# A change to a kernel

A Trainium2 kernel in Tile. Each change is traced through the code before it is run; then its result is given, and at the end why.

## The inputs

From the reference program:

~~~python
D_MODEL = 1024
BATCH = 1
SEQ = 1024
DEPTH = 1
DEC_BATCH = 1
DEC_SEQ = 64
PAST_LEN = 512
CHUNK = 64
Q_BLOCK = 128
NORM_EPS = 1e-6
SSM_D_INNER = 2 * D_MODEL
SSM_HEAD_DIM = 64
SSM_HEADS = SSM_D_INNER // SSM_HEAD_DIM
SSM_GROUPS = 4
SSM_HEADS_PER_GROUP = SSM_HEADS // SSM_GROUPS
SSM_D_STATE = 128
SSM_CONV = 4
SSM_CONV_DIM = SSM_D_INNER + 2 * SSM_GROUPS * SSM_D_STATE
DT_MIN = 1e-3
DT_MAX = 1e-1
ATT_HEADS = 8
ATT_HEAD_DIM = 64
ATT_QK_WIDTH = 2 * ATT_HEADS * ATT_HEAD_DIM
ATT_V_WIDTH = ATT_HEADS * 2 * ATT_HEAD_DIM
ROPE_THETA = 500000.0
ROT_DIM = ATT_HEAD_DIM // 4
D_FF = 2816
FFN_CONV = 3
IN_SIZES = (SSM_D_INNER, SSM_CONV_DIM, SSM_HEADS, ATT_QK_WIDTH, ATT_QK_WIDTH, ATT_V_WIDTH, D_MODEL, D_MODEL)
IN_WIDTH = sum(IN_SIZES)
kernel_name = "hybrid_ssd_diffattn_convffn_stream_step"
~~~

The reference program's inputs, by name, type and shape:

~~~text
x_prompt: float32 [1, 1024, 1024]
x_sample: float32 [1, 64, 1024]
cache_k: float32 [1, 1, 512, 16, 64]
cache_v: float32 [1, 1, 512, 8, 128]
state_ssm: float32 [1, 1, 32, 64, 128]
state_ssm_conv: float32 [1, 1, 3, 3072]
state_ffn_conv: float32 [1, 1, 2, 2816]
norm_mix_w: float32 [1, 1024]
w_in: float32 [1, 1024, 10272]
ssm_conv_w: float32 [1, 4, 3072]
ssm_conv_b: float32 [1, 3072]
ssm_dt_bias: float32 [1, 32]
ssm_a_log: float32 [1, 32]
ssm_d: float32 [1, 32]
ssm_norm_w: float32 [1, 2048]
q_norm_w: float32 [1, 64]
k_norm_w: float32 [1, 64]
lambda_q1: float32 [1, 64]
lambda_k1: float32 [1, 64]
lambda_q2: float32 [1, 64]
lambda_k2: float32 [1, 64]
subln_w: float32 [1, 128]
w_branch_ssm: float32 [1, 2048, 1024]
w_branch_attn: float32 [1, 1024, 1024]
w_out: float32 [1, 1024, 1024]
norm_ffn_w: float32 [1, 1024]
w_up: float32 [1, 1024, 5632]
ffn_conv_w: float32 [1, 3, 2816]
ffn_conv_b: float32 [1, 2816]
w_down: float32 [1, 2816, 1024]
~~~

## The kernel

This version passes the check below. Parts that the changes do not touch are left out, as marked.

~~~python
import math
from itertools import chain
from contextlib import ExitStack
import concourse.bass as bass
import concourse.tile as tile
from concourse import mybir
from concourse._compat import with_exitstack
F32 = mybir.dt.float32
R32 = mybir.dt.float32r
AF = mybir.ActivationFunctionType
ALU = mybir.AluOpType
AX = mybir.AxisListType
PSUM = bass.MemoryType.PSUM
DRAM = bass.MemoryType.DRAM
P = 128
D = 1024
KT = D // P
TP, TS = 1024, 64
T = TP + TS
PAST = 512
WIDE = ((0, 384), (384, 384), (768, 320))
EPS = 1e-6
LAMBDA_INIT = 0.8 - 0.6 * math.exp(0.0)
NEG = -1.0e30
DFF = 2816
FT = DFF // P
NORM = (128, 256, 192, 192, 192, 128)
LN_EXP = "natural_log_exp_and_others"
DOWN = (8, 6, 8)
QW = T // 4
ROWS = dict(fa=4, fb=4, fu=4, fs=2, fp=3, fh=2)
PARTS = ("b11", "t2", "b21", "t3", "t1", "t4", "b22")
FPADW = 2 + TP + 2 + TS
FCONVW = FPADW - 2
CONV_TILES = 24
B_Q, B_K, B_V, B_Z, B_X, B_G = 0, 8, 16, 20, 36, 60
WMAX = 4 * (256 + 16)
ATT_ORDER = (7, 0, 6, 1, 5, 2, 8, 4, 3)
BG = 8
TURNS = ((0, 1), (2,), (3,), (4,), (5,), (6, 7))
QR = 10
QSQ = 1
BF = 3
NXR = 4
NSQ = 3
QUICK = 400
AT = 4
AHEAD_IN = 100
AHEAD = 100
ZR = 3
LAST = 200
ATT_STEPS = 1.9
SCAN_STEPS = 1.5
BRANCH_AT = 4
def group(g):
    return 16 + g, 20 + g, *range(4 * g, 4 * g + 4)
ORDER = (("g", (15, 14)), ("z", range(4)), ("c", group(0)), ("g", range(13, 7, -1)), ("c", group(1)), ("c", group(2)),
         ("z", range(4, 8)), ("c", group(3)), ("z", range(8, 16)), ("g", range(7, 1, -1)))
O_MIX, O_FFN, O_CW, O_CB, O_SN, O_D = 0, 8, 16, 112, 136, 152
O_QN, O_KN, O_FW, O_FB, O_CS = 168, 176, 184, 250, 272
O_FS, O_DTB, O_AL, O_SUB, O_LAM = 344, 388, 420, 452, 580
N_PRM = 836
@with_exitstack
def hybrid_layer(ctx: ExitStack, tc: tile.TileContext, xT, prm, cst, rope, wvd, win, wbs, wba, wout, wup, wdn,
                 ckT, cv, st0, yT, kT, v, ssm, conv, ffn):
    nc = tc.nc
    V, S, G, PE = nc.vector, nc.scalar, nc.gpsimd, nc.tensor
    act = S.activation
    load = nc.sync.dma_start
    dram = ctx.enter_context(tc.tile_pool(name="dram", bufs=1, space=DRAM))
    cp = ctx.enter_context(tc.tile_pool(name="cp", bufs=1))
    def scratch(name, shape, dt=F32):
        return dram.tile(shape, dt, name=name, tag=name)
    q_st, k_st = (scratch(n, [2 * D, T]) for n in ("q_st", "k_st"))
    c_st = scratch("c_st", [2 * D, PAST])
    m_sc, n_sc = scratch("m_sc", [D, T]), scratch("n_sc", [D, T])
# ... lines 77 to 82 left out
    par = cp.tile([P, N_PRM], F32, name="par")
    con = cp.tile([P, 4 * P], F32, name="con")
    ident, ones, tri, blk = (con[:, i * P : (i + 1) * P] for i in range(4))
    eps_t = cp.tile([P, 1], F32, name="eps_t")
    V.memset(eps_t, EPS)
    def col(o):
        return par[:, o : o + 1]
    pm = ctx.enter_context(tc.tile_pool(name="pm", bufs=2, space=PSUM))
    more, at_bank = (None, 0), 0
    def acc(w):
        nonlocal at_bank
        pool, n = more
        at_bank = (at_bank + 1) % (n + 2)
        pool, tag = (pool, "mx") if at_bank < n else (pm, "mm")
        t = pool.tile([P, 512], F32, name=tag, tag=tag)
        return t[:, :w]
    wp = tc.alloc_tile_pool(name="wp", bufs=1, side="right")
    xn_pool = tc.alloc_tile_pool(name="xn", bufs=1, side="right")
    def rows_by_part(name):
        return [[xn_pool.tile([P, KT, w], R32, name=f"{name}_{u}{x}", tag=f"{u}{x}") for u in ("hi", "lo")]
                for x, (c, w) in enumerate(WIDE)]
    xn = rows_by_part("xn")
    extra, turn, ahead, quick = None, 0, AHEAD_IN, QUICK
    def weights(block, k, m, pool=None):
        nonlocal turn
        if pool is None:
            turn = (turn + 1) % 3
        p, b = (pool, 1) if pool is not None else (extra, 1) if extra is not None and turn == 0 else (wp, 2)
        w = p.tile([P, WMAX], F32, name="w_f", tag="w_f", bufs=b)
        hi = p.tile([P, WMAX], R32, name="w_hi", tag="w_hi", bufs=b)
        lo = p.tile([P, WMAX], R32, name="w_lo", tag="w_lo", bufs=b)
        w, hi, lo = (t[:, : k * m].rearrange("p (k m) -> p k m", k=k) for t in (w, hi, lo))
        with tc.high_priority(ahead):
            load(out=w, in_=block.rearrange("p (k m) -> p k m", k=k))
            S.copy(hi, w)
            V.tensor_tensor(out=lo, in0=w, in1=hi, op=ALU.subtract)
        return hi, lo
    def product(ps, terms):
        n = len(terms)
        for i, (a_hi, a_lo, b_hi, b_lo) in enumerate(terms):
            PE.matmul(ps, a_hi, b_hi, start=i == 0, stop=False)
            PE.matmul(ps, a_hi, b_lo, start=False, stop=False)
            PE.matmul(ps, a_lo, b_hi, start=False, stop=i == n - 1)
    def project(block, evac):
        w_hi, w_lo = weights(block, KT, P)
        for (c, w), (hi, lo) in zip(WIDE, xn):
            ps = acc(w)
            product(ps, [(w_hi[:, k], w_lo[:, k], hi[:, k], lo[:, k]) for k in range(KT)])
            with tc.high_priority(quick or ahead):
                evac(ps, c, w)
            yield
    def branch(stage, side, src, wts, gates, adds, out):
        parts = rows_by_part("b")
        for (c, w), (hi, lo) in zip(WIDE, parts):
            for k in range(8):
                if stage is None:
                    for u, t in enumerate((hi, lo)):
                        load(out=t[:, k].bitcast(F32), in_=src[D * u + P * k : D * u + P * (k + 1), c : c + w])
                else:
                    t = stage()[:, :w]
                    load(out=t, in_=src[P * k : P * (k + 1), c : c + w])
                    S.copy(hi[:, k], t)
                    V.tensor_tensor(out=lo[:, k], in0=t, in1=hi[:, k], op=ALU.subtract)
        for ms in TURNS:
            wt = [weights(wts[m], KT, P) for m in ms]
            for (c, w), (hi, lo) in zip(WIDE, parts):
                for m, (w_hi, w_lo) in zip(ms, wt):
                    beside = []
                    for d, r0 in ([(g_sc, gates)] if gates is not None else []) + [(d, 0) for d in adds]:
                        t = side()[:, :w]
                        load(out=t, in_=d[r0 + P * m : r0 + P * (m + 1), c : c + w])
                        beside.append(t)
                    to = beside[0] if beside else side()[:, :w]
                    ps = acc(w)
                    product(ps, [(w_hi[:, k], w_lo[:, k], hi[:, k], lo[:, k]) for k in range(KT)])
                    with tc.high_priority(ahead):
                        if not beside:
                            S.copy(to, ps)
                        elif not adds:
                            V.scalar_tensor_tensor(to, to, 1.0, ps, ALU.add, ALU.mult)
                        else:
                            V.tensor_tensor(out=beside[1], in0=beside[1], in1=ps, op=ALU.add)
                    if adds:
                        V.scalar_tensor_tensor(to, to, 1.0, beside[1], ALU.add, ALU.mult)
                        V.tensor_tensor(out=to, in0=to, in1=beside[2], op=ALU.add)
                    out(m, c, to)
                    yield
    def store(dst):
        return lambda m, c, t: load(out=dst[P * m : P * (m + 1), c : c + t.shape[1]], in_=t)
    def run(gen):
        for _ in gen:
            pass
    def rstd_of(pool, out, mean, w, tag, scale=1.0, top=384, t=None):
        t = t or [pool.tile([P, top], F32, name=f"{tag}{i}", tag=f"{tag}{i}") for i in range(2)]
        u, r = (x[: out.shape[0], :w] for x in t)
        act(u, mean, AF.Ln, bias=eps_t[: out.shape[0]], scale=scale)
        act(r, u, AF.Exp, scale=-0.5)
        act(u, r, AF.Square, scale=math.sqrt(0.5 * scale))
        V.scalar_tensor_tensor(u, mean, EPS / scale, u, ALU.add, ALU.mult)
        V.scalar_tensor_tensor(out, u, -1.5, r, ALU.add, ALU.mult)
    dq = tc.alloc_tile_pool(name="dq", bufs=1)
    nacum, decs = (dq.tile([P, 9, 32], F32, name=n) for n in ("nacum", "decs"))
    dtt = dq.tile([P, 2, 9, 32], F32, name="dtt")
    dt_tok, dtw = dtt[:, 0], dtt[:, 1]
    conv_o = dq.tile([P, CONV_TILES, 6], F32, name="conv_o")
    s1 = ExitStack()
    ps1 = s1.enter_context(tc.tile_pool(name="ps1", bufs=1, space=PSUM))
    more = s1.enter_context(tc.tile_pool(name="psx", bufs=3, space=PSUM)), 3
    def stat(w):
        t = ps1.tile([P, 512], F32, name="st", tag="st", bufs=3)
        return t[:, :w]
    st = tc.alloc_tile_pool(name="st", bufs=1, side="right")
    extra = tc.alloc_tile_pool(name="wx1", bufs=1, side="right")
    first = tc.alloc_tile_pool(name="wx0", bufs=1, side="right")
    with tc.tile_pool(name="nx", bufs=1) as nx:
        S.preload_act_table_set(LN_EXP)
        c = 0
        for x, w in enumerate(NORM):
            xc = nx.tile([P, KT, max(NORM)], F32, name="xc", tag="xc", bufs=3)
            ps = stat(w)
            for k in range(KT):
                load(out=xc[:, k, :w], in_=xT[:, k, c : c + w])
                if x == 0 and k == 3:
                    load(out=con, in_=cst)
            if x == 0:
                load(out=par, in_=prm)
                for a, b, by in ((O_MIX, O_CW, -1.0), (O_CW, O_SN, 0.5), (O_SN, O_D, -0.5), (O_QN, O_FW, -1.0)):
                    V.tensor_scalar_mul(par[:, a:b], par[:, a:b], by)
            for k in range(KT):
                sq = nx.tile([P, max(NORM)], F32, name="nsq", tag="nsq", bufs=NSQ)
                if k % 2:
                    (G if x else V).tensor_tensor(out=sq[:, :w], in0=xc[:, k, :w], in1=xc[:, k, :w], op=ALU.mult)
                else:
                    act(sq[:, :w], xc[:, k, :w], AF.Square)
                PE.matmul(ps, ones, sq[:, :w], start=k == 0, stop=k == KT - 1)
            rs = nx.tile([P, max(NORM)], F32, name="nrs", tag="nrs", bufs=2)
            rstd_of(nx, rs[:, :w], ps, w, "nn", 1.0 / D, max(NORM))
            for k in range(KT):
                xr = nx.tile([P, max(NORM)], F32, name="nxr", tag="nxr", bufs=NXR)
                (G if k % 3 == 2 else V).tensor_tensor(out=xr[:, :w], in0=xc[:, k, :w], in1=rs[:, :w], op=ALU.mult)
                hi, lo = (t[:, k, c % 384 : c % 384 + w] for t in xn[c // 384])
                act(hi, xr[:, :w], AF.Copy, scale=col(O_MIX + k))
                V.scalar_tensor_tensor(lo, xr[:, :w], col(O_MIX + k), hi, ALU.mult, ALU.subtract)
            c += w
    def staged(name):
        return st.tile([P, 384], F32, name=name, tag="zr", bufs=ZR)
    def values(f, dt=None, pools=(None, None)):
        m = 256 if dt is None else 272
        w2 = [weights(win[B_V + 2 * f - 4 + u] if dt is None else wvd[2 * f + u], 4, m, pools[u]) for u in range(2)]
        for i in range(9):
            n = min(P, T - i * P)
            ps = acc(m)[:n]
            hi, lo = (t[:, :, P * (i % 3) : P * (i % 3) + n] for t in xn[i // 3])
            product(ps, [(hi[:, k], lo[:, k],
                          w2[k // 4][0][:, k % 4], w2[k // 4][1][:, k % 4]) for k in range(KT)])
            vo = staged("vo")[:, :256]
            with tc.high_priority(quick or ahead):
                S.copy(vo[:n], ps[:, :256])
                if dt is not None:
                    V.tensor_tensor(out=dt[:n, i, 16 * f : 16 * f + 16], in0=ps[:, 256:],
                                    in1=par[:n, O_DTB + 16 * f : O_DTB + 16 * f + 16], op=ALU.add)
            load(out=v[P * i : P * i + n, 256 * f : 256 * (f + 1)], in_=vo[:n])
            yield
    V.memset(dtw[TS:, 8], 0.0)
    two = [values(0, dtw), values(1, dtw, (extra, first))]
    for _ in range(9):
        for u in two:
            next(u)
    quick = None
    first.release()
    with tc.tile_pool(name="qk", bufs=1) as qk:
        rp = qk.tile([P, 2, T], F32, name="rp")
        load(out=rp, in_=rope)
        wq8 = qk.tile([P, 8], F32, name="wq8")
        V.tensor_scalar_mul(wq8, par[:, O_QN : O_QN + 8], 0.125)
        def row(name, w=T):
            t = qk.tile([P, T], F32, name=name, tag="qr", bufs=QR)
            return t[:, :w]
        def split_out(src, j, n, to):
            hi = qk.tile([P, T], R32, name="qh", tag="qh", bufs=2)[:, :n]
            lo = qk.tile([P, T], R32, name="ql", tag="ql", bufs=2)[:, :n]
            S.copy(hi, src)
            V.tensor_tensor(out=lo, in0=src, in1=hi, op=ALU.subtract)
            for u, t in enumerate((hi, lo)):
                load(out=to[D * u + P * j : D * u + P * (j + 1), :], in_=t.bitcast(F32))
        def heads(blk0, wcol, to, plain):
            ss = row("ss")
            rows = [row("qr") for _ in range(KT)]
            def block(j):
                r = rows[j]
                def evac(ps, c, w):
                    S.copy(r[:, c : c + w], ps)
                    if j == 0:
                        act(ss[:, c : c + w], ps, AF.Square)
                    else:
                        sq = qk.tile([P, 384], F32, name="qsq", tag="qsq", bufs=QSQ)
                        act(sq[:, :w], ps, AF.Square)
                        V.tensor_tensor(out=ss[:, c : c + w], in0=ss[:, c : c + w], in1=sq[:, :w], op=ALU.add)
                return project(win[blk0 + j], evac)
            tiles = [block(j) for j in range(KT)]
            run(chain(*tiles))
            rs = qk.tile([P, T], F32, name="qrs", tag="qrs")
            for c, w in WIDE:
                ps = stat(w)
                PE.matmul(ps, blk, ss[:, c : c + w], start=True, stop=True)
                rstd_of(qk, rs[:, c : c + w], ps, w, "qn", 1.0 / 64)
            def finish(j):
                if plain is not None:
                    load(out=plain[P * j : P * (j + 1), :], in_=rows[j])
                split_out(rows[j], j, T, to)
            for j in range(2, KT):
                V.scalar_tensor_tensor(rows[j], rows[j], wcol(j), rs, ALU.mult, ALU.mult)
                finish(j)
            for j in range(2):
                V.scalar_tensor_tensor(rows[j], rows[j], wcol(j), rs, ALU.mult, ALU.mult)
            for c in (0, T // 2):
                cs = slice(c, c + T // 2)
                t1 = qk.tile([P, T // 2], F32, name="t1", tag="t1")
                t2 = qk.tile([P, T // 2], F32, name="t2", tag="t2")
                x1, x2, co, si = rows[0][:, cs], rows[1][:, cs], rp[:, 0, cs], rp[:, 1, cs]
                V.tensor_tensor(out=t1, in0=x2, in1=si, op=ALU.mult)
                V.tensor_tensor(out=t2, in0=x1, in1=si, op=ALU.mult)
                V.tensor_tensor(out=x1, in0=x1, in1=co, op=ALU.mult)
                V.tensor_tensor(out=x1, in0=x1, in1=t1, op=ALU.subtract)
                V.tensor_tensor(out=x2, in0=x2, in1=co, op=ALU.mult)
                V.tensor_tensor(out=x2, in0=x2, in1=t2, op=ALU.add)
            for j in range(2):
                finish(j)
        def steps():
            small = lambda n: qk.tile([P, 9, 32], F32, name=n, tag=n)
            da, e, t, t2 = (small(n) for n in ("da", "de", "dt", "dt2"))
            u = dtw
            act(e, u, AF.Abs)
            act(e, e, AF.Exp, scale=-1.0)
            V.tensor_scalar_add(t, e, 2.0)
            V.reciprocal(t, t)
            V.tensor_tensor(out=t, in0=t, in1=e, op=ALU.mult)
            V.tensor_tensor(out=t2, in0=t, in1=t, op=ALU.mult)
            V.tensor_scalar(e, t2, 1.0 / 17, None, ALU.mult)
            for n in (15, 13, 11, 9, 7, 5, 3):
                V.scalar_tensor_tensor(e, e, 1.0 / n, t2, ALU.add, ALU.mult)
            V.scalar_tensor_tensor(e, e, 1.0, t, ALU.add, ALU.mult)
            V.tensor_scalar_max(u, u, 0.0)
            V.scalar_tensor_tensor(dt_tok, e, 2.0, u, ALU.mult, ALU.add)
            an = qk.tile([P, 32], F32, name="an")
            act(an, par[:, O_AL : O_AL + 32], AF.Exp)
            V.scalar_tensor_tensor(da, dt_tok, -1.0, an.unsqueeze(1).to_broadcast([P, 9, 32]), ALU.mult, ALU.mult)
            V.memset(da[TS:, 8, :], 0.0)
            flat = lambda x: x.rearrange("p a b -> p (a b)")
            pa = stat(288)
            PE.matmul(pa, tri, flat(da), start=True, stop=True)
            V.tensor_scalar(flat(nacum), pa, -1.0, None, ALU.mult)
            pl = stat(288)
            PE.matmul(pl, ones, flat(da), start=True, stop=True)
            act(flat(decs), pl, AF.Exp)
            V.tensor_tensor(out=flat(dtw), in0=pl, in1=flat(nacum), op=ALU.add)
            act(dtw, dtw, AF.Exp)
            V.tensor_tensor(out=dtw, in0=dtw, in1=dt_tok, op=ALU.mult)
            af = row("af")[:32]
            for c, w in WIDE:
                pf = stat(512)
                for i in range(c // P, -(-(c + w) // P)):
                    n = min(P, T - i * P)
                    PE.matmul(pf[:32, i * P - c : i * P - c + n], da[:n, i], tri[:n, :n], start=True, stop=True)
                V.tensor_copy(af[:, c : c + w], pf[:32, :w])
            load(out=a_sc, in_=af)
        steps()
        heads(B_Q, lambda j: wq8[:, j : j + 1], q_st, None)
        run(values(2))
        run(values(3))
        for j in range(KT):
            ck = row("ck", PAST)
            load(out=ck, in_=ckT[P * j : P * (j + 1), :])
            split_out(ck, j, PAST, c_st)
        heads(B_K, lambda j: col(O_KN + j), k_st, kT)
    s1.close()
    more = None, 0
    ahead = AHEAD
    extra.release()
    extra = None
    cv_pool = tc.alloc_tile_pool(name="cv", bufs=1, side="right")
    seen = {}
    def gate_tiles(tiles):
        for j in tiles:
            def evac(ps, c, w):
                gt = staged("gt")[:, :w]
                seen["tanh"] = act(gt, ps, AF.Tanh, scale=0.5)
                load(out=g_sc[P * j : P * (j + 1), c : c + w], in_=gt)
            yield from project(win[B_G + j], evac)
    def z_tiles(tiles):
        for j in tiles:
            def evac(ps, c, w):
                zr = staged("zr")[:, :w]
                act(zr, ps, AF.Tanh, scale=0.5)
                V.scalar_tensor_tensor(zr, zr, 1.0, ps, ALU.add, ALU.mult)
                load(out=z_sc[P * j : P * (j + 1), c : c + w], in_=zr)
            yield from project(win[B_Z + j], evac)
    def conv_tiles(tiles):
        for f in tiles:
            tail = None
            def evac(ps, c, w):
                nonlocal tail
                n = min(w, TP - c)
                pre = cv_pool.tile([P, 387], F32, name="pre", tag="pre", bufs=2)
                cc = cv_pool.tile([P, 384], F32, name="cc", tag="cc", bufs=3)
                if tail is None:
                    G.memset(pre[:, 0:3], 0.0)
                else:
                    G.tensor_copy(pre[:, 0:3], tail)
                S.copy(pre[:, 3 : 3 + n], ps[:, :n])
                tail, m = pre[:, n : n + 3], w
                if n < w:
                    m = w + 3
                    G.tensor_copy(pre[:, n + 3 : n + 6], par[:, O_CS + 3 * f : O_CS + 3 * f + 3])
                    S.copy(pre[:, n + 6 : w + 6], ps[:, n:])
                    G.tensor_copy(conv_o[:, f, 0:3], tail)
                    G.tensor_copy(conv_o[:, f, 3:6], pre[:, w + 3 : w + 6])
                cw = lambda i: col(O_CW + 4 * f + i)
                act(cc[:, :m], pre[:, :m], AF.Identity, bias=col(O_CB + f), scale=cw(0))
                for i in range(1, 4):
                    V.scalar_tensor_tensor(cc[:, :m], pre[:, i : i + m], cw(i), cc[:, :m], ALU.mult, ALU.add)
                act(pre[:, :m], cc[:, :m], AF.Tanh)
                V.scalar_tensor_tensor(cc[:, :m], pre[:, :m], 1.0, cc[:, :m], ALU.add, ALU.mult)
                load(out=x_sc[P * f : P * (f + 1), c : c + n], in_=cc[:, :n])
                if n < w:
                    load(out=x_sc[P * f : P * (f + 1), c + n : c + w], in_=cc[:, n + 3 : m])
            yield from project(win[B_X + f], evac)
    def stream():
        for kind, which in ORDER:
            yield from {"c": conv_tiles, "z": z_tiles, "g": gate_tiles}[kind](which)
        two = [gate_tiles([j]) for j in (1, 0)]
        for _ in WIDE:
            for u in two:
                yield next(u)
    filler, spare = stream(), 0.0
    def fill(rate):
        nonlocal spare
        spare += rate
        while spare >= 1:
            next(filler, None)
            spare -= 1
    with (tc.tile_pool(name="ak", bufs=1) as ak, tc.tile_pool(name="at", bufs=1) as at,
          tc.tile_pool(name="psc", bufs=1, space=PSUM) as psc, tc.tile_pool(name="psa", bufs=1, space=PSUM) as pa):
        def head_tiles(h):
            def fetch(name, n, b, parts):
                t = ak.tile([P, n], R32, name=name, tag=name, bufs=b)
                for lo, src in parts:
                    load(out=t[lo : lo + src.shape[0]].bitcast(F32), in_=src)
                return t
# ... lines 432 to 438 left out
            v_t = ak.tile([P, 9, P], F32, name="v_t", tag="v_t", bufs=2)
            load(out=v_t[:, :8], in_=v[0:TP, P * h : P * (h + 1)].rearrange("(a p) e -> p a e", p=P))
            load(out=v_t[:TS, 8], in_=v[TP:T, P * h : P * (h + 1)])
            cv_t = ak.tile([P, 4, P], F32, name="cv_t", tag="cv_t", bufs=1)
            load(out=cv_t, in_=cv[:, P * h : P * (h + 1)].rearrange("(a p) e -> p a e", p=P))
            return q_t, kh_t, kl_t, ch_t, cl_t, v_t, cv_t
        def attend(h, i, tiles, o_t, ssq, s0):
# ... lines 446 to 448 left out
            sm = at.tile([P, 2], F32, name="sm", tag="sm", bufs=3)
            mx = at.tile([P, 2], F32, name="mx", tag="mx", bufs=3)
            both = None
            sc = []
            for c in range(2):
                if nk <= 512:
                    if both is None:
                        both = psc.tile([P, 1024], F32, name="sc", tag="sc", bufs=2)
                    ps = both[:, 512 * c : 512 * c + 512]
                else:
                    ps = psc.tile([P, 1024], F32, name="sc", tag="sc", bufs=2)
# ... lines 460 to 480 left out
            for c in range(2):
                p_t = at.tile([P, 1024], F32, name="p_t", tag="p_t", bufs=4)
# ... lines 483 to 491 left out
            for b0 in range(0, nb, 4):
                pt = pa.tile([P, 512], F32, name="pt", tag="pt", bufs=2)
                a4 = at.tile([P, 512], F32, name="a_t", tag="a_t", bufs=AT)
# ... lines 495 to 508 left out
            po = pa.tile([P, 512], F32, name="po", tag="pt", bufs=2)
# ... lines 510 to 521 left out
        def head_out(h, o_t, ssq, s0):
            ms, rs, t0, t1 = (at.tile([P, 9], F32, name=n, tag=n, bufs=2) for n in ("ms", "ors", "on0", "on1"))
# ... lines 524 to 532 left out
            for b0 in range(0, 9, 4):
                pt = pa.tile([P, 512], F32, name="pt2", tag="pt", bufs=2)
# ... lines 535 to 540 left out
                hi, lo = (at.tile([P, 512], R32, name=n, tag="a_t", bufs=AT)[:, :w] for n in ("oh", "ol"))
# ... lines 542 to 545 left out
        tiles = head_tiles(0)
        lam = at.tile([P, 4], F32, name="lam")
        lt = at.tile([P, 512], F32, name="lt", tag="a_t", bufs=AT)[:, :64]
        wsub = at.tile([P, P], F32, name="wsub")
# ... lines 550 to 555 left out
        nlam = at.tile([P, 1], F32, name="nlam")
        V.tensor_tensor(out=nlam, in0=lam[:, 1:2], in1=lam[:, 0:1], op=ALU.subtract)
        V.tensor_scalar_add(nlam, nlam, -LAMBDA_INIT)
        late = []
        for h in range(8):
            if h:
                tiles = head_tiles(h)
            o_t = at.tile([P, 9, P], F32, name="o_t", tag="o_t", bufs=2)
            ssq = at.tile([P, 9], F32, name="ssq", tag="ssq", bufs=2)
            s0 = at.tile([P, 9], F32, name="s0", tag="s0", bufs=2)
# ... lines 566 to 581 left out
    with (tc.tile_pool(name="sin", bufs=1) as sin, tc.tile_pool(name="sp", bufs=1) as sp,
          tc.tile_pool(name="psi", bufs=1, space=PSUM) as psi, tc.tile_pool(name="pss", bufs=1, space=PSUM) as pss):
        more = psi, 1
        def fetch(g, c, w):
            t = sin.tile([P, 6, 384], F32, name="in", tag="in", bufs=2)
            z = sin.tile([P, 4, 384], F32, name="zin", tag="zin", bufs=2)[:, :, :w]
            four = slice(4 * P * g, 4 * P * (g + 1))
            for u in range(2):
                load(out=t[:, u, :w], in_=x_sc[P * (16 + 4 * u + g) : P * (17 + 4 * u + g), c : c + w])
            for d, src in ((t[:, 2:, :w], x_sc), (z, z_sc)):
                load(out=d, in_=src[four, c : c + w].rearrange("(j p) t -> p j t", p=P))
            return t[:, 0:2], t[:, 2:6], z
        def front(g, ch, o, bx, xs):
            L = P if ch < 8 else TS
            c0, cs = P * ch, slice(o, o + L)
            h8 = slice(8 * g, 8 * g + 8)
            bc = sin.tile([P, 8, P], F32, name="bc", tag="bc", bufs=4)
            load(out=bc[:, :, :L], in_=a_sc[h8, c0 : c0 + L].unsqueeze(0).to_broadcast([P, 8, L]))
            e2 = sp.tile([P, 4, P], F32, name="e2", tag="e2", bufs=3)
# ... lines 601 to 603 left out
            tr = psi.tile([P, 512], F32, name="tr", tag="tr")
            for j in range(4):
                PE.transpose(tr[:L, P * j : P * (j + 1)], xs[:, j, cs], ident)
            cb = psi.tile([P, 512], F32, name="cb", tag="cb")
            PE.transpose(cb[:L, 0:P], bx[:, 0, cs], ident)
            PE.matmul(cb[:L, P : P + L], bx[:, 0, cs], bx[:, 1, cs], start=True, stop=True)
            b_cb = sp.tile([P, 2 * P], F32, name="b_cb", tag="b_cb", bufs=3)
            S.copy(b_cb[:L, : P + L], cb[:L, : P + L])
            xx = sp.tile([P, 2, 8, 64], F32, name="xx", tag="xx", bufs=2)
# ... lines 613 to 620 left out
        def back(g, ch, bx, y, state, start, L, cs, bc, e2, b_cb, xdt, xw):
            h8 = slice(8 * g, 8 * g + 8)
            yi = psi.tile([P, 4, P], F32, name="yi", tag="yi")
# ... lines 624 to 628 left out
            if state is not None:
                ye = pss.tile([P, 4, P], F32, name="ye", tag="ye")
# ... lines 631 to 636 left out
            up = pss.tile([P, 512], F32, name="stp", tag="stp")
            PE.matmul(up, b_cb[:L, :P], xw[:L].rearrange("p e q -> p (e q)"), start=True, stop=True)
            new = sp.tile([P, 512], F32, name="state", tag="state", bufs=2)
# ... lines 640 to 648 left out
        def gated(g, c, w, xs, zt, y):
            for j in range(4):
                V.scalar_tensor_tensor(y[:, j], xs[:, j, :w], col(O_D + 4 * g + j), y[:, j], ALU.mult, ALU.add)
            G.tensor_tensor(out=y, in0=y, in1=zt, op=ALU.mult)
            act(zt, y, AF.Square)
            G.tensor_tensor(out=zt[:, 0:2], in0=zt[:, 0:2], in1=zt[:, 2:4], op=ALU.add)
            G.tensor_tensor(out=zt[:, 0], in0=zt[:, 0], in1=zt[:, 1], op=ALU.add)
        def normed(g, c, w, xs, zt, y):
            rows = slice(4 * P * g, 4 * P * (g + 1))
            part = lambda d: d[rows, c : c + w].rearrange("(j p) t -> p j t", p=P)
            ps = psi.tile([P, 512], F32, name="gst", tag="cb")[:, :w]
            PE.matmul(ps, ones, zt[:, 0], start=True, stop=True)
            rs = sp.tile([P, 384], F32, name="grs", tag="grs", bufs=2)[:, :w]
            with tc.high_priority(ahead):
                S.copy(rs, ps)
            rstd_of(sp, rs, rs, w, "gn", 0.25 / 512)
            for j in range(4):
                V.scalar_tensor_tensor(y[:, j], y[:, j], col(O_SN + 4 * g + j), rs, ALU.mult, ALU.mult)
            load(out=part(y_sc), in_=y)
        def scan():
# ... lines 669 to 671 left out
            def begin(i, g, c, w, o):
                return front(g, (c + o) // P, o, *got[i][:2])
            coming = begin(*steps[0])
            for n, (i, g, c, w, o) in enumerate(steps):
                now, coming = coming, begin(*steps[n + 1]) if n + 1 < len(steps) else None
                if c == 0 and o == 0:
                    state = None
                    start = sp.tile([P, 512], F32, name="start", tag="start")
# ... lines 680 to 682 left out
                if o == 0:
                    y = sp.tile([P, 4, 384], F32, name="y", tag="y", bufs=2)
# ... lines 685 to 699 left out
        def stage():
            return bs.tile([P, 384], F32, name="b_f", tag="b_f", bufs=BF)
        def side():
            return bs.tile([P, 384], F32, name="b_g", tag="b_g", bufs=BG)
        def branch_tiles():
            nonlocal bs
            with tc.issue_after(seen["tanh"].ins):
                S.preload_act_table_set(LN_EXP)
            cv_pool.release()
            st.release()
            bs = tc.alloc_tile_pool(name="bs", bufs=1, side="right")
            yield from branch(None, side, o_sc, wba, D, (), store(m_sc))
            yield from branch(stage, side, y_sc[:D], wbs[0], None, (), store(n_sc))
# ... lines 713 to 717 left out
        load(out=conv, in_=conv_o)
# ... lines 719 to 721 left out
    units = tc.alloc_tile_pool(name="un", bufs=1)
    def unit(pool, tag):
        return pool.tile([P, 4, QW], R32, name=tag, tag=tag)
    mix = [[[unit(units, f"m{q}{h}{x}") for x in range(2)] for h in range(2)] for q in range(4)]
    def mixed(m, c, t):
        w = t.shape[1]
        for q in range(c // QW, -(-(c + w) // QW)):
            a, b = max(c, QW * q), min(c + w, QW * (q + 1))
            hi, lo = (u[:, m % 4, a - QW * q : b - QW * q] for u in mix[q][m // 4])
            S.copy(hi, t[:, a - c : b - c])
            V.tensor_tensor(out=lo, in0=t[:, a - c : b - c], in1=hi, op=ALU.subtract)
# ... lines 733 to 735 left out
    beyond = tc.alloc_tile_pool(name="un2", bufs=1, side="right")
    rows = tc.alloc_tile_pool(name="rw", bufs=1)
    psf = ctx.enter_context(tc.tile_pool(name="psf", bufs=1, space=PSUM))
    more = ctx.enter_context(tc.tile_pool(name="psm", bufs=5, space=PSUM)), 5
# ... lines 740 to 743 left out
    def row(tag, name, dt=F32):
        w = {"fa": 4 * QW, "fb": 4 * QW + 8, "fp": 2 * QW + 4}.get(tag, 2 * QW)
        return rows.tile([P, w], dt, name=name, tag=tag, bufs=ROWS[tag])
    def couple(t, n=2):
        return t[:, : n * QW].rearrange("p (a t) -> p a t", a=n)
    def split(hi, lo, src):
        S.copy(hi, src)
        V.tensor_tensor(out=lo, in0=src, in1=hi, op=ALU.subtract)
    x1 = [[] for _ in range(4)]
    sums = [None] * 4
    B = {}
    kept = {}
    def kept_weights(block, at):
        w = wp.tile([P, WMAX], F32, name="w_f", tag="w_f", bufs=2)[:, :1024]
        hi, lo = (unit(*u).rearrange("p a t -> p (a t)")[:, :1024] for u in home[at])
        with tc.high_priority(ahead):
            load(out=w, in_=block)
            split(hi, lo, w)
        return hi, lo
# ... lines 763 to 789 left out
    def norm(q):
        ps = psf.tile([P, 512], F32, name="st2", tag="st2")[:, :QW]
        for i, s in enumerate(sums[q]):
            PE.matmul(ps, ones, s, start=i == 0, stop=i == 1)
        t = [row("fu", "n2") for _ in range(2)]
        rs = t[1][:, :QW]
        rstd_of(rows, rs, ps, QW, "n2", 1.0 / D, t=t)
        yield
        for k in range(KT):
            x = x1[q][k // 4][:, k % 4]
            V.scalar_tensor_tensor(x, x, col(O_FFN + k), rs, ALU.mult, ALU.mult)
    def part(name, s, *src):
        hi, lo = B[name, s] = [unit(*at) for at in home[name, s]]
        n = 4 // len(src)
        for j, t in enumerate(src):
            js = slice(n * j, n * (j + 1))
            split(hi[:, js], lo[:, js], t)
# ... lines 807 to 809 left out
        V.tensor_tensor(out=b11, in0=b12, in1=b11, op=ALU.subtract)
# ... lines 811 to 813 left out
        V.tensor_tensor(out=b12, in0=b22, in1=b12, op=ALU.subtract)
# ... lines 815 to 820 left out
    def left_parts(f, early=None):
        a = []
        for r in range(2):
            w = wp.tile([P, WMAX], F32, name="w_f", tag="w_f", bufs=2)
# ... lines 825 to 828 left out
        G.tensor_tensor(out=s1, in0=q21, in1=q22, op=ALU.add)
        G.tensor_tensor(out=s2, in0=s1, in1=q11, op=ALU.subtract)
        def own(src):
            t = row("fa", "wh", R32)
            hi, lo = t[:, :512], t[:, 544:1056]
            split(hi, lo, src)
            return hi, lo
# ... lines 836 to 843 left out
        G.tensor_tensor(out=q21, in0=q11, in1=q21, op=ALU.subtract)
        yield 3, own(q21)
        t = [wp.tile([P, WMAX], R32, name=n, tag=n, bufs=2) for n in ("w_hi", "w_lo")]
# ... lines 847 to 850 left out
        G.tensor_tensor(out=s2, in0=q12, in1=s2, op=ALU.subtract)
        hi, lo = (wp.tile([P, WMAX], R32, name=n, tag=n, bufs=2)[:, :512] for n in ("w_hi", "w_lo"))
        split(hi, lo, s2)
        yield 6, (hi, lo)
    def first_half():
        for q in range(2):
            yield from norm(q)
            yield
            part("b11", q, x1[q][0])
            yield
            part("b21", q, x1[q][1])
            yield
# ... lines 863 to 867 left out
        for _ in range(2):
# ... lines 869 to 887 left out
    def hidden_row(r):
        name, s = PARTS[r % 14 // 2], r % 2
        hi, lo = (unit(*at) for at in home[name, s])
        t = couple(row("fb", "hr"), 4)
        load(out=t, in_=h_sc[P * r : P * (r + 1), :].rearrange("p (a t) -> p a t", a=4))
        split(hi, lo, t)
        return [u.rearrange("p a t -> p (a t)") for u in (hi, lo)]
# ... lines 895 to 902 left out
        def pile(key, p, s, start):
            if start:
                banks[key, s] = acc(QW)
            ps, w, b = banks[key, s], left[f][p], B[PARTS[p], s]
            for k in range(4):
                c = slice(P * k, P * (k + 1))
                for i, (x, y) in enumerate(((0, 0), (0, 1), (1, 0))):
                    PE.matmul(ps, w[x][:, c], b[y][:, k], start=start and k == i == 0, stop=k == 3 and i == 2,
                              skip_group_check=not start)
            return ps
        def gate(h):
            n = 544 + 2 * h
            cc = both[:, 548 * h : 548 * h + 548]
            cw = lambda i: col(O_FW + 3 * f + i)
            act(cc[:, :n], pre[h][:, :n], AF.Identity, bias=col(O_FB + f), scale=cw(0))
            for i in range(1, 3):
                V.scalar_tensor_tensor(cc[:, :n], pre[h][:, i : i + n], cw(i), cc[:, :n], ALU.mult, ALU.add)
            act(cc[:, :n], cc[:, :n], AF.Silu)
            return cc
        def put(h, cc):
            for o, d, n in ((0, 0, 544),) if h == 0 else ((0, 0, 480), (480, 482, 64)):
                G.tensor_tensor(out=hb[h][:, o : o + n], in0=hb[h][:, o : o + n], in1=cc[:, d : d + n], op=ALU.mult)
            load(out=h_sc[P * f : P * (f + 1), 544 * h : 544 * (h + 1)], in_=hb[h][:, :544])
        at = yield
        for _ in range(14):
# ... lines 928 to 955 left out
    def begun(f):
        u = pair(f)
        next(u)
        return u
    def more_left(f):
        x = next(coming, None)
        if x is not None:
            left.setdefault(f, {})[x[0]] = x[1]
# ... lines 964 to 970 left out
    for _ in range(2):
# ... lines 972 to 989 left out
    load(out=ffn, in_=ffn_o)
    k0, path = 0, (x1_sc, x2_sc, x3_sc, yT)
    for g, n in enumerate(DOWN):
        while len(hid) < min(FT, k0 + n):
            hid.append(hidden_row(len(hid)))
        for m in range(KT):
# ... lines 996 to 998 left out
            load(out=x, in_=path[g][P * m : P * (m + 1), :])
            for c, w in WIDE:
                ps = acc(w)
                product(ps, [(w_hi[:, i], w_lo[:, i], *(u[:, c : c + w] for u in hid[k0 + i])) for i in range(n)])
                V.tensor_tensor(out=x[:, c : c + w], in0=x[:, c : c + w], in1=ps, op=ALU.add)
                if g == 2 and m == KT - 1:
                    load(out=yT[P * m :, c : c + w], in_=x[:, c : c + w])
            if g < 2 or m < KT - 1:
                load(out=path[g + 1][P * m : P * (m + 1), :], in_=x)
            if g < 2 and len(hid) < FT and (g == 0 and len(hid) < 14 or g == 1):
                hid.append(hidden_row(len(hid)))
        k0 += n
    rows.release()
    beyond.release()
    units.release()
    wp.release()
def pack(inputs):
    import numpy as np
    A = {k: np.asarray(a) for k, a in inputs.items()}
    def blocks(w, m=P):
        k, n = w.shape
        return np.ascontiguousarray(w.reshape(k // P, P, n // m, m).transpose(2, 1, 0, 3).reshape(n // m, P, -1))
    def rows(v):
        return v.reshape(-1, P).T
    w = A["w_in"][0]
    cut = np.cumsum([0, 2048, 3072, 32, 1024, 1024, 1024, 1024, 1024])
    z, xbc, dt, q, k, v, gs, ga = (w[:, a:b] for a, b in zip(cut[:-1], cut[1:]))
    by_dim = lambda x: x.reshape(D, 16, 64).transpose(0, 2, 1).reshape(D, D)
    vb = v.reshape(2, 4, P, 4, 256).transpose(3, 0, 2, 1, 4)
    db = dt.reshape(2, 4, P, 2, 16).transpose(3, 0, 2, 1, 4)
    wvd = np.concatenate([vb[:2], db], 4).reshape(4, P, -1)
    vb = vb[2:].reshape(4, P, 1024)
    win = np.concatenate([blocks(by_dim(q)), blocks(by_dim(k)), vb, blocks(z), blocks(xbc), blocks(gs), blocks(ga)])
    wd = A["w_down"][0]
    parts, k0 = [], 0
    for n in DOWN:
        s = wd[P * k0 : P * (k0 + n)].reshape(n, P, 8, P).transpose(1, 2, 0, 3)
        parts.append(s.reshape(P, -1))
        k0 += n
    x = np.concatenate([A["x_prompt"][0], A["x_sample"][0]], 0)
    rep = lambda a: np.broadcast_to(a.reshape(1, -1), (P, a.size))
    hd = lambda a: np.repeat(a.reshape(8, 8).T, 16, axis=0)
    prm = np.concatenate([
        rows(A["norm_mix_w"][0]), rows(A["norm_ffn_w"][0]),
        A["ssm_conv_w"][0].reshape(4, 24, P).transpose(2, 1, 0).reshape(P, 96), rows(A["ssm_conv_b"][0]),
        rows(A["ssm_norm_w"][0]), rows(np.repeat(A["ssm_d"][0], 64)),
        hd(A["q_norm_w"][0]), hd(A["k_norm_w"][0]),
        A["ffn_conv_w"][0].reshape(3, FT, P).transpose(2, 1, 0).reshape(P, 3 * FT), rows(A["ffn_conv_b"][0]),
        A["state_ssm_conv"][0, 0].reshape(3, 24, P).transpose(2, 1, 0).reshape(P, 72),
        A["state_ffn_conv"][0, 0].reshape(2, FT, P).transpose(2, 1, 0).reshape(P, 2 * FT),
        rep(A["ssm_dt_bias"][0]), rep(A["ssm_a_log"][0]), rep(A["subln_w"][0]),
        rep(A["lambda_q1"][0]), rep(A["lambda_k1"][0]), rep(A["lambda_q2"][0]), rep(A["lambda_k2"][0]),
    ], 1)
    i = np.arange(P)
    cst = np.concatenate([np.eye(P), np.ones((P, P)), i[:, None] <= i[None, :], (i[:, None] % 16) == (i[None, :] % 16)], 1)
    pos = np.concatenate([np.arange(TP), PAST + np.arange(TS)]).astype(np.float32)
    freq = np.power(np.float32(500000.0), -np.arange(8, dtype=np.float32) * np.float32(2.0) / np.float32(16))
    ang = (pos[None, :] * freq[:, None].astype(np.float32)).astype(np.float64)
    tab = lambda f: np.repeat(f(ang), 16, axis=0)
    rope = np.stack([tab(np.cos), tab(np.sin)], 1)
    f = lambda a: np.ascontiguousarray(a, dtype=np.float32)
    return {
        "xT": f(x.T.reshape(KT, P, T).transpose(1, 0, 2)), "prm": f(prm), "cst": f(cst), "rope": f(rope),
        "wvd": f(wvd), "win": f(win), "wbs": f(blocks(A["w_branch_ssm"][0]).reshape(8, P, 2, 1024).transpose(2, 0, 1, 3)),
        "wba": f(blocks(A["w_branch_attn"][0])), "wout": f(blocks(A["w_out"][0])), "wup": f(blocks(A["w_up"][0])),
        "wdn": f(np.concatenate(parts, 1)),
        "ckT": f(A["cache_k"][0, 0].transpose(2, 1, 0).reshape(D, PAST)),
        "cv": f(A["cache_v"][0, 0].reshape(PAST, D)),
        "st0": f(A["state_ssm"][0, 0].transpose(2, 0, 1).reshape(P, 2 * D)),
    }
_OUTS = [((D, T), "float32"), ((D, T), "float32"), ((T, D), "float32"), ((2, P, 2 * D), "float32"),
         ((P, CONV_TILES, 6), "float32"), ((P, FT, 4), "float32")]
def unpack(got):
    import numpy as np
    yT, kT, v, ssm, conv, ffn = got
    c = np.ascontiguousarray
    y = yT.T
    k = kT.reshape(64, 16, T).transpose(2, 1, 0)
    vv = v.reshape(T, 8, P)
    st = ssm.reshape(2, P, 32, 64).transpose(0, 2, 3, 1)
    cn = conv.transpose(2, 1, 0).reshape(2, 3, 3072)
    fn = ffn.transpose(2, 1, 0).reshape(2, 2, DFF)
    return (c(y[None, :TP]), c(y[None, TP:]),
            c(k[None, None, :TP]), c(vv[None, None, :TP]), c(st[0][None, None]), c(cn[0][None, None]), c(fn[0][None, None]),
            c(k[None, None, TP:]), c(vv[None, None, TP:]), c(st[1][None, None]), c(cn[1][None, None]), c(fn[1][None, None]))
def kernel(**inputs):
    import numpy as _np
    import concourse.bacc as _bacc
    import concourse.tile as _tile
    from concourse import mybir as _mybir
    from concourse.bass_utils import run_bass_kernel_spmd as _run
    nc = _bacc.Bacc("TRN2", target_bir_lowering=False, num_devices=1)
    arrays, args = {}, []
    for name, a in pack(inputs).items():
        arrays[f"in_{name}_dram"] = a
        args.append(nc.dram_tensor(f"in_{name}_dram", a.shape, _mybir.dt.from_np(a.dtype), kind="ExternalInput").ap())
    for i, (shape, dtype) in enumerate(_OUTS):
        dt = _mybir.dt.from_np(_np.dtype(dtype))
        args.append(nc.dram_tensor(f"out_{i}_dram", shape, dt, kind="ExternalOutput").ap())
    with _tile.TileContext(nc, schedule_with_timeline_sim=True) as tc:
        hybrid_layer(tc, *args)
    r = _run(nc, [arrays], core_ids=[0])
    return unpack([r.results[0][f"out_{i}_dram"] for i in range(len(_OUTS))])
~~~

## The check

Each version is built for the chip and then run in the instruction-level simulator with its race detector on. The run must end, and the outputs must be finite and agree with the reference within bounds. A version can fail by a data race, a semaphore race, a deadlock, NaN or inf, wrong values, a read of memory that it has not written, or a refusal by the build. The simulator fills memory that was never written with NaN and refuses most reads of bytes that still belong to an earlier tile. Tile gives a tile its slot at its first write; tiles of one tag take their slots in the order in which the code first writes them, while other ready work may be reordered; a deadlock over slots is found when the kernel is built. The race detector takes semaphore waits and drains, with what follows from them, as order. Queue order serves between TensorE's matmuls and transposes, except in the row-tile case below; on another engine it does not order a compute instruction's write after an earlier compute instruction's read, whatever the distance. It also counts as data races, when nothing orders them, two engines on one PSUM bank and 32-partition quadrant, reads included; two matmuls from different row tiles of one tiling mode into one bank and quadrant; and two Pool instructions in which different Q7 cores both read or both write the same 16 partitions, the cores being counted from each operand's start partition. A wait on an engine's compute instruction covers its earlier compute instructions. Most reads of SBUF or PSUM bytes last written under another tensor's name are refused, padding included.

## Change 1, to the kernel above

~~~diff
--- before.py
+++ after.py
@@ -41,8 +41,8 @@
 QR = 10
 QSQ = 1
 BF = 3
-NXR = 4
-NSQ = 3
+XR = 5
+ROOTS = ((0, 1), (1, 3), (3, 6), (6, 9))
 QUICK = 400
 AT = 4
 AHEAD_IN = 100
@@ -61,7 +61,7 @@
 O_FS, O_DTB, O_AL, O_SUB, O_LAM = 344, 388, 420, 452, 580
 N_PRM = 836
 @with_exitstack
-def hybrid_layer(ctx: ExitStack, tc: tile.TileContext, xT, prm, cst, rope, wvd, win, wbs, wba, wout, wup, wdn,
+def hybrid_layer(ctx: ExitStack, tc: tile.TileContext, xT, xt, prm, cst, rope, wvd, win, wbs, wba, wout, wup, wdn,
                  ckT, cv, st0, yT, kT, v, ssm, conv, ffn):
     nc = tc.nc
     V, S, G, PE = nc.vector, nc.scalar, nc.gpsimd, nc.tensor
@@ -194,36 +194,34 @@
     st = tc.alloc_tile_pool(name="st", bufs=1, side="right")
     extra = tc.alloc_tile_pool(name="wx1", bufs=1, side="right")
     first = tc.alloc_tile_pool(name="wx0", bufs=1, side="right")
-    with tc.tile_pool(name="nx", bufs=1) as nx:
-        S.preload_act_table_set(LN_EXP)
+    rtok = dq.tile([P, 9], F32, name="rtok")
+    nx = tc.alloc_tile_pool(name="nx", bufs=1)
+    S.preload_act_table_set(LN_EXP)
+    load(out=par[:, :O_CW], in_=prm[:, :O_CW])
+    load(out=par[:, O_DTB:O_AL], in_=prm[:, O_DTB:O_AL])
+    V.tensor_scalar_mul(par[:, :O_CW], par[:, :O_CW], -1.0)
+    def plain_rows():
         c = 0
         for x, w in enumerate(NORM):
             xc = nx.tile([P, KT, max(NORM)], F32, name="xc", tag="xc", bufs=3)
-            ps = stat(w)
             for k in range(KT):
                 load(out=xc[:, k, :w], in_=xT[:, k, c : c + w])
-                if x == 0 and k == 3:
-                    load(out=con, in_=cst)
-            if x == 0:
-                load(out=par, in_=prm)
-                for a, b, by in ((O_MIX, O_CW, -1.0), (O_CW, O_SN, 0.5), (O_SN, O_D, -0.5), (O_QN, O_FW, -1.0)):
-                    V.tensor_scalar_mul(par[:, a:b], par[:, a:b], by)
             for k in range(KT):
-                sq = nx.tile([P, max(NORM)], F32, name="nsq", tag="nsq", bufs=NSQ)
-                if k % 2:
-                    (G if x else V).tensor_tensor(out=sq[:, :w], in0=xc[:, k, :w], in1=xc[:, k, :w], op=ALU.mult)
-                else:
-                    act(sq[:, :w], xc[:, k, :w], AF.Square)
-                PE.matmul(ps, ones, sq[:, :w], start=k == 0, stop=k == KT - 1)
-            rs = nx.tile([P, max(NORM)], F32, name="nrs", tag="nrs", bufs=2)
-            rstd_of(nx, rs[:, :w], ps, w, "nn", 1.0 / D, max(NORM))
-            for k in range(KT):
-                xr = nx.tile([P, max(NORM)], F32, name="nxr", tag="nxr", bufs=NXR)
-                (G if k % 3 == 2 else V).tensor_tensor(out=xr[:, :w], in0=xc[:, k, :w], in1=rs[:, :w], op=ALU.mult)
                 hi, lo = (t[:, k, c % 384 : c % 384 + w] for t in xn[c // 384])
-                act(hi, xr[:, :w], AF.Copy, scale=col(O_MIX + k))
-                V.scalar_tensor_tensor(lo, xr[:, :w], col(O_MIX + k), hi, ALU.mult, ALU.subtract)
+                act(hi, xc[:, k, :w], AF.Copy, scale=col(O_MIX + k))
+                V.scalar_tensor_tensor(lo, xc[:, k, :w], col(O_MIX + k), hi, ALU.mult, ALU.subtract)
             c += w
+            yield
+    def token_roots():
+        V.memset(rtok, 1.0)
+        for a, b in ROOTS:
+            for i in range(a, b):
+                n = min(P, T - i * P)
+                t = nx.tile([P, D], F32, name="xt", tag="xt", bufs=3)
+                load(out=t[:n], in_=xt[P * i : P * i + n, :])
+                act(t[:n], t[:n], AF.Square, accum_out=rtok[:n, i : i + 1])
+            rstd_of(nx, rtok[:, a:b], rtok[:, a:b], b - a, "nt", 1.0 / D, 9)
+            yield
     def staged(name):
         return st.tile([P, 384], F32, name=name, tag="zr", bufs=ZR)
     def values(f, dt=None, pools=(None, None)):
@@ -237,19 +235,38 @@
                           w2[k // 4][0][:, k % 4], w2[k // 4][1][:, k % 4]) for k in range(KT)])
             vo = staged("vo")[:, :256]
             with tc.high_priority(quick or ahead):
-                S.copy(vo[:n], ps[:, :256])
-                if dt is not None:
-                    V.tensor_tensor(out=dt[:n, i, 16 * f : 16 * f + 16], in0=ps[:, 256:],
-                                    in1=par[:n, O_DTB + 16 * f : O_DTB + 16 * f + 16], op=ALU.add)
+                if dt is None:
+                    S.copy(vo[:n], ps[:, :256])
+                else:
+                    act(vo[:n], ps[:, :256], AF.Copy, scale=rtok[:n, i : i + 1])
+                    V.scalar_tensor_tensor(dt[:n, i, 16 * f : 16 * f + 16], ps[:, 256:], rtok[:n, i : i + 1],
+                                           par[:n, O_DTB + 16 * f : O_DTB + 16 * f + 16], ALU.mult, ALU.add)
             load(out=v[P * i : P * i + n, 256 * f : 256 * (f + 1)], in_=vo[:n])
             yield
     V.memset(dtw[TS:, 8], 0.0)
     two = [values(0, dtw), values(1, dtw, (extra, first))]
-    for _ in range(9):
+    more_rows, roots = plain_rows(), token_roots()
+    next(more_rows)
+    next(roots)
+    next(two[0])
+    next(more_rows)
+    next(two[1])
+    next(roots)
+    for a, b in ((O_CW, O_DTB), (O_AL, N_PRM)):
+        load(out=par[:, a:b], in_=prm[:, a:b])
+    for a, b, by in ((O_CW, O_SN, 0.5), (O_SN, O_D, -0.5), (O_QN, O_FW, -1.0)):
+        V.tensor_scalar_mul(par[:, a:b], par[:, a:b], by)
+    run(more_rows)
+    run(roots)
+    load(out=con, in_=cst)
+    for _ in range(8):
         for u in two:
             next(u)
     quick = None
+    nx.release()
     first.release()
+    extra.release()
+    extra = None
     with tc.tile_pool(name="qk", bufs=1) as qk:
         rp = qk.tile([P, 2, T], F32, name="rp")
         load(out=rp, in_=rope)
@@ -258,6 +275,25 @@
         def row(name, w=T):
             t = qk.tile([P, T], F32, name=name, tag="qr", bufs=QR)
             return t[:, :w]
+        rrow = qk.tile([P, T], F32, name="rrow")
+        for c, w in WIDE:
+            ps = stat(512)
+            for i in range(c // P, -(-(c + w) // P)):
+                n = min(P, T - i * P)
+                dg = qk.tile([P, P], F32, name="dg", tag="dg", bufs=2)
+                V.tensor_scalar_mul(dg[:n, :n], ident[:n, :n], rtok[:n, i : i + 1])
+                PE.matmul(ps[:, i * P - c : i * P - c + n], ones[:n, :], dg[:n, :n], start=True, stop=True)
+            S.copy(rrow[:, c : c + w], ps[:, :w])
+        def rooted_rows():
+            parts = rows_by_part("xn")
+            for (c, w), (hi, lo) in zip(WIDE, parts):
+                for k in range(KT):
+                    x = qk.tile([P, 384], F32, name="xr", tag="xr", bufs=XR)[:, :w]
+                    load(out=x, in_=xT[:, k, c : c + w])
+                    V.tensor_tensor(out=x, in0=x, in1=rrow[:, c : c + w], op=ALU.mult)
+                    act(hi[:, k], x, AF.Copy, scale=col(O_MIX + k))
+                    V.scalar_tensor_tensor(lo[:, k], x, col(O_MIX + k), hi[:, k], ALU.mult, ALU.subtract)
+            return parts
         def split_out(src, j, n, to):
             hi = qk.tile([P, T], R32, name="qh", tag="qh", bufs=2)[:, :n]
             lo = qk.tile([P, T], R32, name="ql", tag="ql", bufs=2)[:, :n]
@@ -265,7 +301,7 @@
             V.tensor_tensor(out=lo, in0=src, in1=hi, op=ALU.subtract)
             for u, t in enumerate((hi, lo)):
                 load(out=to[D * u + P * j : D * u + P * (j + 1), :], in_=t.bitcast(F32))
-        def heads(blk0, wcol, to, plain):
+        def heads(blk0, wcol, to, plain, root=None):
             ss = row("ss")
             rows = [row("qr") for _ in range(KT)]
             def block(j):
@@ -280,12 +316,24 @@
                         V.tensor_tensor(out=ss[:, c : c + w], in0=ss[:, c : c + w], in1=sq[:, :w], op=ALU.add)
                 return project(win[blk0 + j], evac)
             tiles = [block(j) for j in range(KT)]
-            run(chain(*tiles))
+            run(chain(*tiles[: KT - 2]))
+            for _ in WIDE:
+                for u in tiles[KT - 2 :]:
+                    next(u)
+            yield
             rs = qk.tile([P, T], F32, name="qrs", tag="qrs")
             for c, w in WIDE:
-                ps = stat(w)
+                ps, to_rs = stat(w), rs[:, c : c + w]
                 PE.matmul(ps, blk, ss[:, c : c + w], start=True, stop=True)
-                rstd_of(qk, rs[:, c : c + w], ps, w, "qn", 1.0 / 64)
+                if root is None:
+                    rstd_of(qk, to_rs, ps, w, "qn", 1.0 / 64)
+                else:
+                    r = root[:, c : c + w]
+                    ms = ss[:, c : c + w]
+                    V.tensor_tensor(out=ms, in0=r, in1=ps, op=ALU.mult)
+                    V.tensor_tensor(out=ms, in0=ms, in1=r, op=ALU.mult)
+                    rstd_of(qk, to_rs, ms, w, "qn", 1.0 / 64)
+                    V.tensor_tensor(out=to_rs, in0=to_rs, in1=r, op=ALU.mult)
             def finish(j):
                 if plain is not None:
                     load(out=plain[P * j : P * (j + 1), :], in_=rows[j])
@@ -308,6 +356,7 @@
                 V.tensor_tensor(out=x2, in0=x2, in1=t2, op=ALU.add)
             for j in range(2):
                 finish(j)
+            yield
         def steps():
             small = lambda n: qk.tile([P, 9, 32], F32, name=n, tag=n)
             da, e, t, t2 = (small(n) for n in ("da", "de", "dt", "dt2"))
@@ -347,19 +396,20 @@
                 V.tensor_copy(af[:, c : c + w], pf[:32, :w])
             load(out=a_sc, in_=af)
         steps()
-        heads(B_Q, lambda j: wq8[:, j : j + 1], q_st, None)
+        q_heads = heads(B_Q, lambda j: wq8[:, j : j + 1], q_st, None, rrow)
+        next(q_heads)
+        xn = rooted_rows()
+        run(q_heads)
         run(values(2))
         run(values(3))
         for j in range(KT):
             ck = row("ck", PAST)
             load(out=ck, in_=ckT[P * j : P * (j + 1), :])
             split_out(ck, j, PAST, c_st)
-        heads(B_K, lambda j: col(O_KN + j), k_st, kT)
+        run(heads(B_K, lambda j: col(O_KN + j), k_st, kT))
     s1.close()
     more = None, 0
     ahead = AHEAD
-    extra.release()
-    extra = None
     cv_pool = tc.alloc_tile_pool(name="cv", bufs=1, side="right")
     seen = {}
     def gate_tiles(tiles):
@@ -1058,7 +1108,7 @@
     rope = np.stack([tab(np.cos), tab(np.sin)], 1)
     f = lambda a: np.ascontiguousarray(a, dtype=np.float32)
     return {
-        "xT": f(x.T.reshape(KT, P, T).transpose(1, 0, 2)), "prm": f(prm), "cst": f(cst), "rope": f(rope),
+        "xT": f(x.T.reshape(KT, P, T).transpose(1, 0, 2)), "xt": f(x), "prm": f(prm), "cst": f(cst), "rope": f(rope),
         "wvd": f(wvd), "win": f(win), "wbs": f(blocks(A["w_branch_ssm"][0]).reshape(8, P, 2, 1024).transpose(2, 0, 1, 3)),
         "wba": f(blocks(A["w_branch_attn"][0])), "wout": f(blocks(A["w_out"][0])), "wup": f(blocks(A["w_up"][0])),
         "wdn": f(np.concatenate(parts, 1)),
~~~

### Trace

1. Inventory in diff order.
 - Constants: NXR and NSQ go; XR=5 and ROOTS arrive.
 - Signature: a new DRAM input `xt`; `pack` gains "xt" second.
 - Norm block: `rtok` [P,9] in `dq`; `nx` becomes a manual pool; generators `plain_rows` (tag xc) and `token_roots` (tags xt, nt0, nt1); `par` loaded in pieces.
 - `values`: evacuation scaled by `rtok`.
 - Driver: interleaved `next` calls, late load of `con`, `nx`, `first` and `extra` released before `qk`.
 - `qk`: `rrow`, `dg` (2 slots), `xr` (5 slots), `rooted_rows`.
 - `heads`: a generator with `root`; the last two blocks interleave. Its call sites change, and the late `extra.release()` goes.

2. Argument order. `pack` yields xT, xt, prm, cst; the signature takes xT, xt, prm, cst. `f(x)` is [1088,1024], and `xt[P*i : P*i+n, :]` ends at 1024+64. In bounds.

3. Is `par` read before it is written? `plain_rows` needs columns 0..7, inside `par[:, :O_CW]` = 0..15, loaded and multiplied by -1 first. `values(0)` and `values(1)` read 388..419, exactly `O_DTB:O_AL`. The remainder, 16..387 and 420..835, is loaded before `wq8` reads 168..175. The scalings cover the same ranges as before, once each. `con` is loaded after `run(roots)`; its first reader is now the `dg` build in `qk`, since the ones-matmul is gone.

4. Driver trips. The first `next(more_rows)` writes columns 0..127 of `xn[0]`; the first `next(roots)` finishes column 0 of `rtok`; `next(two[0])` then reads exactly those. The second row trip writes 128..383, after which `two[1]` does token block 0. `run(more_rows)` writes c=384, 576, 768, 960, local offsets 0, 192, 0, 192, the last ending at 320 of part 2. Roots do (0,1), (1,3), (3,6), (6,9). Eight more rounds make nine trips for each `values`. Every read has an earlier traced writer, for which Tile makes the waits.

5. Sign and values. `rstd_of` ends with `(u - 1.5) * r`, so its result is minus the root. `hi` now holds x times minus the weight, and the `rtok` multiplication restores the sign in V and dt. Bias is added after the scale, as it must be. `out` aliases `mean` in the `rtok` call: `mean` is last read by the fourth operation, `out` written by the fifth, so nothing is lost. Rows 64..127 of column 8 hold 1.0 from `V.memset(rtok, 1.0)`, so the full-height Ln reads no NaN. `accum_out` supplies a row sum in the other entries; the fp32 accumulator is a documented ScalarE output.

6. Operand rules in `values`. `V.scalar_tensor_tensor(dt..., ps, rtok, par...)` has one PSUM tensor input and an SBUF pointer scalar, within the Trainium skill's PSUM rule of at most one PSUM tensor input on VectorE. ScalarE and VectorE both read the `ps` bank; Tile serializes same-bank accesses of two engines within a tensor, which closes the collision question.

7. Does `rrow` come out right? `ones[:n,:]` transposed times diagonal `dg[:n,:n]` puts `rtok[j]` on all 128 partitions. For c=768, i=6,7,8 writes 128+128+64=320 columns, precisely what `S.copy(... ps[:, :w])` reads. Each `start=True` clears the bank's bits but leaves the finished columns' data, per the Trainium skill's PSUM page. The lone K=64 matmul starts at row 0, so two row tiles of one tiling mode do not meet. Only written parts of `dg` are read.

8. Q normalization. Raw rows must be multiplied by r. `ms` becomes r*ps*r, the sum of squares after rooting; `to_rs` then gains another r. The final `rows[j]*wcol*rs` carries minus weight, minus inverse norm and r: correct. `ms` overwrites `ss` columns after PE read them, a tracked dependency; each product has at most one PSUM input.

9. Could rebinding `xn` leave a stale or early read? `xn = rooted_rows()` is at the level of `hybrid_layer`, so it changes the variable closed over by `project` and `values`. All Q projections are traced by `next(q_heads)`, before the new tiles; V2, V3, K and all later streams use rooted rows. The new tiles share tags `hi0..lo2` at one slot each, hence their first writes await the old tiles' last matmuls. Those matmuls depend on nothing in the new rows, so no cycle forms. All KT planes at full w are written.

10. Weight slots. With `extra` None, `weights` always uses `wp`, two slots per tag. Interleaved blocks 6 and 7 hold two, and `values(2)` holds two; in `qk` no place holds three. During `two`, turns 1 and 2 take `wp`, and the second generator takes `extra` and `first`: four separate homes. Each of blocks 6 and 7 gets three `next` calls, finishing all WIDE evacuations. For `qr`, af + ss + 8 rows = 10 = QR.

11. Release order: opened on the right were wp, xn, st, wx1, wx0. `first` goes before `extra`, last in, first out; `nx` is on the left and leaves before `qk` opens.

12. Space in `qk`, bytes per partition. Left: cp 3360+2048+32=5440; dq 5184+64=5248; qk formerly 87712, now plus rrow 4352, dg 1024, xr 7680 = 100768. Right: wp 26112, xn 69632, st 4608 = 100352. Total 211808, below about 208 KiB. The addition 13056 exactly equals the vanished `wx1`, so net growth is `rtok`'s 64. In the earlier phase nx is about 36 KiB and the whole about 173 KB. Attention and scan cannot be summed, being partly left out; growth there is at most 64 bytes, if dq is still live.

13. Weighing. No certain fault emerges. The riskiest new access is the second set of `xn` tiles over the first; one-slot tags plus the earlier tracing of Q's matmuls close it. The remaining doubt is the narrow space total and unseen phases. The forecast is a pass.

Verdict before the run: it passes the check (chance of passing: 83 in 100).

### Result

The version passed the check.

## Why change 1 passed

A near version read memory that it had not written, or went out of bounds:

~~~text
RuntimeError: Attempt to read data for sbuf tensor rtok_116 (id: 19) accessed memory that's uninitialized
~~~

From that version to this one:

~~~diff
--- before.py
+++ after.py
@@ -199,4 +199,5 @@
     S.preload_act_table_set(LN_EXP)
     load(out=par[:, :O_CW], in_=prm[:, :O_CW])
+    load(out=par[:, O_DTB:O_AL], in_=prm[:, O_DTB:O_AL])
     V.tensor_scalar_mul(par[:, :O_CW], par[:, :O_CW], -1.0)
     def plain_rows():
@@ -247,19 +248,19 @@
     more_rows, roots = plain_rows(), token_roots()
     next(more_rows)
-    for i in range(9):
-        if i == 0:
-            next(two[0])
-            next(more_rows)
-            next(roots)
-            load(out=par[:, O_CW:], in_=prm[:, O_CW:])
-            for a, b, by in ((O_CW, O_SN, 0.5), (O_SN, O_D, -0.5), (O_QN, O_FW, -1.0)):
-                V.tensor_scalar_mul(par[:, a:b], par[:, a:b], by)
-            next(two[1])
-            run(more_rows)
-            load(out=con, in_=cst)
-            run(roots)
-        else:
-            for u in two:
-                next(u)
+    next(roots)
+    next(two[0])
+    next(more_rows)
+    next(two[1])
+    next(roots)
+    for a, b in ((O_CW, O_DTB), (O_AL, N_PRM)):
+        load(out=par[:, a:b], in_=prm[:, a:b])
+    for a, b, by in ((O_CW, O_SN, 0.5), (O_SN, O_D, -0.5), (O_QN, O_FW, -1.0)):
+        V.tensor_scalar_mul(par[:, a:b], par[:, a:b], by)
+    run(more_rows)
+    run(roots)
+    load(out=con, in_=cst)
+    for _ in range(8):
+        for u in two:
+            next(u)
     quick = None
     nx.release()
~~~

The easiest place to break is the order in which the driver advances its generators. A generator's instructions exist only once `next` reaches them. The first trip of `values(0, dtw)` reads `rtok[:n, 0:1]` as a scale and `par` columns 388 to 403 as dt bias.

In the near version `next(two[0])` and `next(more_rows)` came before the first `next(roots)`. Neither `V.memset(rtok, 1.0)` nor the first `accum_out` had been issued, so `act(vo[:n], ps[:, :256], AF.Copy, scale=rtok[:n, i : i + 1])` read bytes without a writer. The message names `rtok_116` as uninitialized; that this reader raised it is likely, since the message names no instruction.

Here `next(roots)` stands before `next(two[0])`, so the memset and the root of column 0 precede the read, and Tile makes the wait from that dependency. The near version also loaded `par[:, O_CW:]` after `next(two[0])`, a second unwritten read (not run separately); `load(out=par[:, O_DTB:O_AL], in_=prm[:, O_DTB:O_AL])` closes it.

The deciding rule, that a read needs an earlier writer, comes from the check and the message; the order comes from the code.

On a chip. No chip run of this version is shown, and a pass in the simulator leaves that open.

The trace in hindsight. The forecast was right. Step 4 decided it: the first `next(roots)` finishes column 0 before `next(two[0])` reads it. Step 3 closed the dt-bias columns likewise. Step 13 instead ranks the second `xn` tiles as riskiest, while the near run failed on `rtok`.

One number is off. Step 12, "the whole about 173 KB": cp 5440, dq 5248, nx 36992, right side 100352 and the two wx pools 26112 give 174144 bytes, still far below about 208 KiB. Its `qk` sum of 211808 recounts exactly. Step 10's "no place holds three" does not cover `left_parts`, partly left out.

The pass settles the doubts over space and slots for the build.

To carry over. When straight-line code is split into generators advanced by `next`, list for each first trip the tiles and parameter columns it reads, and check that the trip or load writing them is advanced earlier in the driver.
